# A change to a kernel

A Trainium2 kernel in raw Bass. Each change is traced through the code before it is run; then its result is given, and at the end why.

## The inputs

From the reference program:

~~~python
D_MODEL = 2048
BATCH = 1
SEQ = 256
DEPTH = 2
D_MIX = D_MODEL
HEAD_DIM = 128
N_HEADS_A = 8
N_HEADS_B = 8
D_A = N_HEADS_A * HEAD_DIM
D_B = N_HEADS_B * HEAD_DIM
IDX_HEADS = 16
IDX_DIM = 64
TOPK_MAX = 256
Q_BLOCK = 128
RET_CHUNK = 128
N_BUCKETS = 32
MAX_EXACT = 16
MAX_DISTANCE = 128
ROPE_BASE = 10000.0
EPS = 1e-6
IN_SIZES = (D_A, HEAD_DIM, HEAD_DIM, D_A, IDX_HEADS * IDX_DIM, IDX_DIM, IDX_HEADS, D_B, D_B, D_B, D_B)
N_IN = 2 * D_A + 2 * HEAD_DIM + IDX_HEADS * IDX_DIM + IDX_DIM + IDX_HEADS + 4 * D_B
DEPTH_2 = 1
PLE_DIM = 256
D_CONV = D_MODEL // 2
CONV_K = 3
D_REC = D_MODEL // 2
HG_HEAD_DIM = 128
HG_HEADS = D_REC // HG_HEAD_DIM
HG_VDIM = D_REC // HG_HEADS
CHUNK = 64
LB_FLOOR = 1e-30
IN_SPLITS = [D_CONV, D_CONV, D_CONV, D_CONV,
             D_REC, D_REC, D_REC, D_REC,
             D_MODEL, D_MODEL]
IN_COLS = sum(IN_SPLITS)
_drawn_inputs = setup_inputs
def setup_inputs(seed=0):
    out = dict(first_inputs(seed))
    for name, value in second_inputs(seed + 1).items():
        if name != "x":
            out[name + "_2"] = value
    return out
def setup_inputs(seed=0):
    import zlib
    import numpy as np
    out = dict(_drawn_inputs(seed))
    spreads = {}
    factors = {'q_norm_gain': 8.0,
     'k_norm_gain': 8.0,
     'ret_norm_gain': 4.968,
     'norm_mix_g_2': 4.236,
     'hg_norm_g_2': 64.0,
     'ple_norm_g_2': 64.0,
     'final_norm_g_2': 7.743,
     'p_2': 8.0,
     'w_ple_gate_2': 8.0,
     'w_ple_proj_2': 8.0}
    for name, (base, spread) in spreads.items():
        noise = np.random.default_rng([zlib.crc32(name.encode()), seed]).standard_normal(out[name].shape)
        drawn = base * np.exp(spread * noise) if base else spread * noise
        out[name] = __import__('jax').numpy.asarray(drawn.astype(out[name].dtype))
    for name, factor in factors.items():
        out[name] = (out[name] * factor).astype(out[name].dtype)
    return out
~~~

## The kernel

This version passes the check below. Parts that the changes do not touch are left out, as marked.

~~~python
from contextlib import ExitStack, contextmanager
import math
import numpy as np
import concourse.bass as bass
from concourse import mybir
F32 = mybir.dt.float32
F32R = mybir.dt.float32r
BF16 = mybir.dt.bfloat16
I32 = mybir.dt.int32
U8 = mybir.dt.uint8
ALU = mybir.AluOpType
ACT = mybir.ActivationFunctionType
# ... lines 13 to 94 left out
class Seen:
# ... lines 96 to 102 left out
    def ahead(self, n):
        v = self.next(n)
        self.n -= n
        return v
# ... lines 107 to 117 left out
def build(nc, x, c, positions, rel_bias, norm_gain, w_mod, b_mod, w_in, q_norm_gain, k_norm_gain, ret_norm_gain,
# ... lines 119 to 121 left out
    with ctx:
# ... lines 123 to 284 left out
        qt_ready = sem("qt_ready")
# ... lines 286 to 298 left out
        rs_ready = sem("rs_ready")
        rst_ready = sem("rst_ready")
        ret_out = sem("ret_out")
        ret_taken = sem("ret_taken")
        ret_var = sem("ret_var")
        ret_root = sem("ret_root")
        yb_ready = sem("yb_ready")
        act_acc = sem("act_acc")
        lb_stats = sem("lb_stats")
        lb_exp = sem("lb_exp")
        lbc_ready = sem("lbc_ready")
        hg_in = sem("hg_in")
        hg_turned = sem("hg_turned")
        hg_sig = sem("hg_sig")
        hg_f = sem("hg_f")
        hg_ln = sem("hg_ln")
        hg_w = sem("hg_w")
        hg_b = sem("hg_b")
        hg_d1 = sem("hg_d1")
        hg_d2 = sem("hg_d2")
        hg_x1 = sem("hg_x1")
        hg_x2 = sem("hg_x2")
        hg_rstd = sem("hg_rstd")
        hg_a = sem("hg_a")
        hg_at = sem("hg_at")
        hg_axr = sem("hg_axr")
        hg_o = sem("hg_o")
        hg_ss = sem("hg_ss")
        hg_y = sem("hg_y")
        cv_in = sem("cv_in")
        cv_turned = sem("cv_turned")
        cv_u = sem("cv_u")
        cv_pad = sem("cv_pad")
        cv_y = sem("cv_y")
        ya_hi = sem("ya_hi")
        ya_lo = sem("ya_lo")
        p_landed = sem("p_landed")
        fin_g = sem("fin_g")
        fin_ready = sem("fin_ready")
        s_out = sem("s_out")
        x_rows = x[0].rearrange("(m p) d -> p m d", p=P)
        out_rows = out[0].rearrange("(m p) d -> p m d", p=P)
        def ktiles(w):
            return w.rearrange("(k p) n -> p k n", p=P)
        wm = [ktiles(w_mod[l]) for l in range(DEPTH)]
        wi = [ktiles(w_in[l]) for l in range(DEPTH)]
        wo = [ktiles(w_out[l]) for l in range(DEPTH)]
        wi2 = ktiles(w_in_2[0])
        wa2, wb2, wo2 = ktiles(w_a_out_2[0]), ktiles(w_b_out_2[0]), ktiles(w_o_2[0])
        wg2, wp2 = ktiles(w_ple_gate_2[0]), ktiles(w_ple_proj_2[0])
        def full(w):
            return lambda j, col, n: w[:, 4 * j:4 * j + 4, ds(col, n)]
        def two(j, col, n):
            return (wb2 if j < 2 else wa2)[:, 4 * (j % 2):4 * (j % 2) + 4, ds(col, n)]
        REC, GATES = 4096, 8192
        W2_PARTS = [(REC, 2), (REC + 1024, 4), (REC + 3072, 2), (GATES, 8)]
        CG, BG, XA, ZA = 0, 1024, 2048, 3072
        CONV_PAIRS = [(CG, BG), (XA, ZA), (CG + CH, XA + CH), (BG + CH, ZA + CH)]
        def slots_of_chunks():
            plan, item, piece = [{}, {}], 0, 4 * 8
            for l in range(DEPTH):
                for k in range(NCH + 5):
                    rows, mods = [], {}
                    for j in range(4):
                        rows.append(item % RAW)
                        item += 1
                        if 2 * j + 1 in PIECES[l].get(k, ()):
                            mods[2 * j + 1] = piece // 4, piece % 4, item % RAW
                            item, piece = item + 1, piece + 1
                    plan[l][k] = rows, mods
                assert item % RAW == 0 and piece % 4 == 0
            return plan
        PLAN = slots_of_chunks()
        SUM_AT, TAKE_AT = {}, {}
        for l in range(DEPTH):
            for k in range(NCH + 5):
# ... lines 375 to 384 stand in the diff
        block = ctx.enter_context(nc.Block())
        @block.sync
        def _(sp):
            free = Seen(sp, raw_read)
            sp.dma_start(kst[:, :], consts).then_inc(s_const, 16)
            sp.dma_start(vcol[0:96, 0:P], b_mod.rearrange("l (k p) -> (l k) p", p=P)).then_inc(s_vec, 16)
            sp.dma_start(vcol[96:128, 0:P], norm_gain.rearrange("l (k p) -> (l k) p", p=P)).then_inc(s_vec, 16)
            for name, ap in (("c", c), ("norm_mix_g_2", norm_mix_g_2), ("hg_norm_g_2", hg_norm_g_2),
                             ("ple_norm_g_2", ple_norm_g_2), ("lb_param_2", lb_param_2),
                             ("ret_norm_gain", ret_norm_gain), ("q_norm_gain", q_norm_gain),
                             ("k_norm_gain", k_norm_gain)):
                o, k = V2[name]
                sp.dma_start(xn[o:o + k, 0, 0, :], ap.rearrange("l (k p) -> (l k) p", p=P)).then_inc(s_vec, 16)
            o, k = V2["conv_w_2"]
            sp.dma_start(xn[o:o + k, 0, 0, :], conv_w_2[0].rearrange("t (k p) -> (t k) p", p=P)).then_inc(s_vec, 16)
            sp.dma_start(scr[:, 5376:6016], levels.rearrange("p n t -> p (n t)")).then_inc(s_levels, 16)
            def pieces(src, col, n, width=CH, kts=4):
                for j in range(RAW):
                    sp.wait_ge(raw_read, free.next(2))
                    sp.dma_start(raw[:, j, 0:kts, 0:width], src(j, col, width)).then_inc(raw_landed[j], 16)
            with loop(sp, 8, {free: 8}) as i:
                pieces(full(wm[0]), i * CH, CH)
            def land(slot, src, width=CH):
                sp.wait_ge(raw_read, free.next(2))
                sp.dma_start(raw[:, slot, :, 0:width], src).then_inc(raw_landed[slot], 16)
            for l in range(DEPTH):
                for k, g in enumerate(CHUNKS + [NCH] + [0, 1, 2, 3]):
                    rows, mods = PLAN[l][k]
                    w, width = full(wi[l] if k <= NCH else wo[l]), TAIL if g == NCH else CH
                    for j in range(4):
                        land(rows[j], w(j, g * CH, width), width)
                        if 2 * j + 1 in mods:
                            n, q, slot = mods[2 * j + 1]
                            land(slot, full(wm[n // 12])(q, n % 12 * CH, CH))
            for col, n in W2_PARTS:
                with loop(sp, n, {free: 8}) as i:
                    pieces(full(wi2), col + i * CH, CH)
            for pair in CONV_PAIRS:
                for col in pair:
                    pieces(full(wi2), col, CH)
            with loop(sp, 4, {free: 8}) as i:
                pieces(two, i * CH, CH)
            with loop(sp, 4, {free: 8}) as i:
                pieces(full(wo2), i * CH, CH)
            with loop(sp, 4, {free: 8}) as i:
                pieces(full(wg2), i * CH, CH)
            for j in range(RAW):
                sp.wait_ge(raw_read, free.next(2))
                sp.dma_start(raw[:, j, 0:2, :], wp2[:, :, j * CH:(j + 1) * CH]).then_inc(raw_landed[j], 16)
            for m in range(M):
                sp.wait_ge(fin_ready, m + 1)
                sp.dma_start(out_rows[:, m, :], proj[:, m, 0:D]).then_inc(s_out, 16)
            sp.wait_ge(s_out, 16 * M)
        @block.tensor
        def _(pe):
            pe.sem_inc(split_used, SPL)
            pe.sem_inc(turned, 2)
            pe.sem_inc(mod_summed, 2)
            pe.sem_inc(qn_turned, 2)
            pe.sem_inc(hg_turned, 1)
            pe.sem_inc(cv_turned, 2)
            lo = Seen(pe, raw_read, 8)
            taken = Seen(pe, acc_taken)
            t_in, t_lo = Seen(pe, turn_in), Seen(pe, turn_lo)
            def gemm(turns, halves, group, width=CH, side=None, side_per=None, at=None, drain=True,
                     turning=None, turned_x=False, ready=None):
                def turn_pair(p):
                    for k in (2 * p, 2 * p + 1):
                        pe.wait_ge(turn_in, t_in.next())
                        pe.wait_ge(turn_lo, t_lo.next())
                        for m in range(M):
                            tr = pe.transpose(tps[:, k % 2, m * P:(m + 1) * P], xn[:, k % 2, m, :], ident)
                        tr.then_inc(turned, 1)
                assert turns == 1 or not at
                def body(t, first):
                    for x, (slot, kts) in enumerate(halves):
                        buf = x // group % 2
                        if ready and first:
                            ready(x)
                        if turned_x and first and x < 8:
                            t_lo.skip(2)
                            pe.wait_ge(turn_lo, t_lo.ahead(2))
                        if turning is not None and first and x < 8:
                            if x == 0 and turning == 0:
                                turn_pair(0)
                            if x < 7 and 2 * x + 2 >= turning:
                                turn_pair(x + 1)
                            if x == 7:
                                pe.wait_ge(turn_lo, t_lo.ahead(2))
                        if x % group == 0:
                            pe.wait_ge(acc_taken, taken.next())
                        pe.wait_ge(raw_read, lo.next())
                        for u, kt in enumerate(kts):
                            for m in range(M):
                                hi_m, lo_m = (a[:, kt, m * P:(m + 1) * P] for a in (ht_hi, ht_lo))
                                start, stop = x % group == 0 and u == 0, x % group == group - 1 and u == len(kts) - 1
                                o = acc[:, buf, m, 0:width]
                                pe.matmul(o, hi_m, w_hi[:, slot, u, 0:width], start=start, stop=False)
                                pe.matmul(o, hi_m, w_lo[:, slot, u, 0:width], start=False, stop=False)
                                mm = pe.matmul(o, lo_m, w_hi[:, slot, u, 0:width], start=False, stop=stop)
                        mm.then_inc(split_used, 1)
                        if at:
                            l, k = at[0], at[1] + x // 8
                            if x % 8 in PLAN[l][k][1]:
# ... lines 489 to 494 stand in the diff
                if drain:
                    pe.wait_ge(acc_taken, taken.ahead(2))
                per = {taken: len(halves) // group, lo: len(halves)}
                if turns == 1:
                    body(0, True)
                elif side or turning is not None:
                    body(0, True)
                    with loop(pe, turns - 1, {**per, **(side_per or {})}) as i:
                        body(i + 1, False)
                else:
                    with loop(pe, turns, per) as i:
                        body(i, False)
            def chunk_halves(n):
                return [(h % SPL, (2 * h, 2 * h + 1)) for h in range(8)] * n
            early = [0]
            def early_pair(p, source, wait):
                if p == 0:
                    early[0] = t_lo.n
                wait(p)
                for e in range(2):
                    pe.wait_ge(turn_lo, t_lo.ahead(0))
                    for m in range(M):
                        o = e * S + m * P
                        tr = pe.transpose(tps[:, p % 2, o:o + P], source(2 * p + e, m), ident)
                tr.then_inc(turned, 2)
                t_lo.skip(2)
            def early_side(at, source, wait):
                def side(t, x, first):
                    if at < x <= at + 6:
                        early_pair(x - at - 1, source, wait)
                return side
            def late_side(source, wait):
                def side(t, x, first):
                    if x == 3 or x == 4:
                        early_pair(x + 3, source, wait)
                return side
            def early_ready(x):
                if x < 8:
                    pe.wait_ge(turn_lo, early[0] + 2 * x + 4)
            def x_columns(k, m):
                return xres[:, m, k * P:(k + 1) * P]
            def turn(n):
                with loop(pe, n, {t_in: 2, t_lo: 2}):
                    for b in range(2):
                        pe.wait_ge(turn_in, t_in.next())
                        pe.wait_ge(turn_lo, t_lo.next())
                        for m in range(M):
                            tr = pe.transpose(tps[:, b, m * P:(m + 1) * P], xn[:, b, m, :], ident)
                        tr.then_inc(turned, 1)
            pe.wait_ge(s_vec, 16 * 11)
            pe.wait_ge(s_const, 16)
            pe.transpose(tps[:, 0, 0:P], vcol[:, 0:P], ident)
            pe.transpose(tps[:, 0, P:P + NV2], xn[0:NV2, 0, 0, :], ident[0:NV2, 0:NV2]).then_inc(vec_turned, 1)
            m_taken = Seen(pe, mod_taken)
            m_ready = Seen(pe, mod_ready)
            def mod_sums(src, b, parts=1):
                pe.wait_ge(mod_taken, m_taken.next())
                if parts == 1:
                    pe.wait_ge(mod_ready, m_ready.next())
                for j in range(4):
                    for e in range(parts):
                        mm = pe.matmul(tps[:, 1, j:j + 1], src[:, b, e, j * P:(j + 1) * P], ones,
                                       start=e == 0, stop=e == parts - 1)
                mm.then_inc(mod_summed, 1)
            def spread_keys(n):
                if n >= 2:
                    pe.wait_ge(spread_read, n - 1)
                w, g0 = (S, 2 * n) if n < 16 else (P, 4 * (n - 16))
                b_t = bucket_b[:, 0:S] if n < 16 else bucket_b[:, S:S + P]
                for e in range(CH // w):
                    at = P * (g0 + e)
                    mm = pe.matmul(key_cols[:, n % 2, e * w:(e + 1) * w], key_pick[:, at:at + P], b_t,
                                   start=True, stop=True)
                mm.then_inc(keys_spread, 1)
            def look_up(n):
                if n == 16:
# ... lines 571 to 606 left out
            qn, qtr, prb, ptr, yr = (Seen(pe, s) for s in (qn_ready, qt_ready, probs_ready, pt_ready, y_ready))
# ... lines 608 to 623 left out
            def index_start(t, x, first):
                if x == 12:
                    pe.wait_ge(acc_taken, taken.ahead(1))
# ... lines 627 to 651 left out
            def heads(t, x, first):
                if first and x == 0:
                    pe.wait_ge(kt_ready, ktt.next())
                    pe.wait_ge(mod_taken, m_taken.ahead(1))
                if x % 8 == 5:
                    pe.wait_ge(mod_taken, m_taken.ahead(1))
                for b in range(2):
# ... lines 659 to 663 left out
                    if x % 8 == 2:
                        pe.wait_ge(qt_ready, qtr.next())
# ... lines 666 to 681 left out
            def retention(l, u):
                p, n = u // 6, u % 6
                if u == 0 or u == 6:
                    pe.wait_ge(mod_taken, m_taken.ahead(1))
                for b in range(2):
# ... lines 687 to 694 left out
                    if n == 2:
                        if p == 0:
                            pe.wait_ge(y_ready, yr.ahead(2))
# ... lines 698 to 710 left out
            for l in range(DEPTH):
                pe.wait_ge(mod_taken, m_taken.ahead(1))
# ... lines 713 to 719 left out
                else:
                    gemm(2, chunk_halves(2), 8, side=heads, side_per={a: 4 for a in (qn, qtr, prb, ptr, yr)}, drain=False)
                gemm(1, chunk_halves(2), 8, at=(l, 12), side=lambda t, x, first: retention(l, x), drain=False)
                gemm(1, chunk_halves(1), 8, at=(l, 14), width=TAIL, side=lambda t, x, first: retention(l, 16 + x), drain=False)
                if l == 0:
                    pe.wait_ge(mod_taken, m_taken.ahead(1))
# ... lines 726 to 793 left out
            def conv_second(t, x, first):
                if x in (2, 3, 5, 6):
                    conv_turn((2, 3, 5, 6).index(x) % 2, gate=False)
                if 10 <= x < 14:
                    if x == 10:
                        pe.wait_ge(hg_y, 1 + NH)
                    for b in range(2):
                        col = 3072 + (2 * (x - 10) + b) * P
                        pe.wait_ge(cv_y, cy.ahead(1 + b))
# ... lines 803 to 806 left out
            def outputs_ready(x):
                if x < 4:
                    pe.wait_ge(turn_lo, t_lo.ahead(2) - 6 + 2 * x)
                else:
                    pe.wait_ge(ya_lo, 2 * x - 6)
            def last_gates(t, x, first):
                if first and (x == 1 or x == 3):
                    pe.wait_ge(turn_lo, t_lo.ahead(2))
# ... lines 815 to 847 left out
            pe.wait_ge(turn_lo, t_lo.ahead(2))
            gemm(1, [(j, (0, 1)) for j in range(4)], 1)
        @block.scalar
        def _(act):
# ... lines 852 to 869 left out
            def split(turns, nh, group, width=CH, halves=2, evac=None, side=None, side_per=None, at=None,
# ... lines 871 to 875 left out
                def body(t, first):
                    for x in range(nh):
                        j = x // halves % RAW
                        if at:
                            rows, mods = PLAN[at[0]][at[1] + x // 8]
                            j = rows[x % 8 // 2]
# ... lines 882 to 887 left out
                        if at and x % 8 in mods:
                            landed[mods[x % 8][2]].skip(16)
# ... lines 890 to 999 left out
            def to_proj(width=CH, func=ACT.Copy, base=0, step=CH, rows=False):
                def evac(g, b):
                    if rows:
# ... lines 1003 to 1006 left out
            for l in range(DEPTH):
# ... lines 1008 to 1057 left out
                def heads(t, x, first):
# ... lines 1059 to 1061 left out
                    if n == 4:
                        for b in range(2):
                            act.wait_ge(qn_turned, qnt.next())
                            act.activation(qt[:, b, :], tps[:, b, 0:S], ACT.Copy, scale=v2("q_norm_gain", l))\
                               .then_inc(qt_ready, 1)
# ... lines 1067 to 1169 left out
            for col, n in W2_PARTS:
                if col >= GATES:
                    evac = to_proj(func=ACT.Sigmoid, base=4096, rows=True)
                else:
                    evac = to_proj(func=ACT.Copy if col == REC + 1024 else ACT.Silu, base=col - REC, rows=True)
# ... lines 1175 to 1188 left out
                if x in (6, 9, 12, 15):
                    conv_in((x - 6) // 3 % 2)
            def conv_second(t, x, first):
                if x in (6, 7, 9, 10):
                    conv_in((6, 7, 9, 10).index(x) % 2)
                if x >= 14:
                    for k in (2 * x - 28, 2 * x - 27):
                        turn_tile(k, v2("hg_norm_g_2", k), None)
            def outputs(t, x, first):
                if first and x < 2:
                    for k in (2 * x + 4, 2 * x + 5):
                        turn_tile(k, v2("hg_norm_g_2", k), None)
                if first and x in (2, 3, 6, 7):
                    for k in range(2) if x == 2 else range(2, 4) if x == 3 else range(2 * x - 8, 2 * x - 6):
                        act.wait_ge(cv_y, 2 + (NH if k < 4 else NH - 4 + k + 1))
                        act.activation(ht_hi[:, NH + k, :], yp[:, k, :], ACT.Copy).then_inc(ya_hi, 1)
            def conv_evac(pair):
                def evac(g, b):
                    col = pair[g]
                    o = cg2[:, :, col:col + CH] if col < BG else proj[:, :, col - BG:col - BG + CH]
                    scaled_by_row(o, b, ACT.Silu if col >= ZA else ACT.Copy)
                return evac
            for pair, side in zip(CONV_PAIRS, (hgrn_end, None, conv_first, conv_second)):
                evac = conv_evac(pair)
                split(1, 16, 8, evac=evac, side=side, prior=prior, flush=False)
                prior = evac, 1
                ngroups += 2
            split(3, 8, 4, side=outputs, prior=prior)
            split(1, 8, 4, side=lambda t, x, first: early_tiles(x, 0, False))
            def last_inputs(t, x, first):
                early_tiles(x, None, True)
                if x == 10:
                    act.dma_start(proj[:, :, 6144:6400], p_2[0, 0].rearrange("(m p) d -> p m d", p=P))\
                       .then_inc(p_landed, 16)
                    act.dma_start(proj[:, 0, 4096:6144], final_norm_g_2.partition_broadcast(P)).then_inc(fin_g, 16)
            split(1, 16, 8, side=last_inputs)
            split(1, 16, 8, side=lambda t, x, first: early_tiles(x, 8, False, "ple_norm_g_2"))
            def gate_columns(t, x, first):
                early_tiles(x, None, True, "ple_norm_g_2")
                row_steps(x, lambda g: act.wait_ge(acc_taken, ngroups + 8 + g + 1), 3 * DEPTH + 2)
            def embedding_tiles(t, x, first):
                if x == 14:
                    early_pair(0)
            gate_first, gate_last = (to_proj(func=ACT.Sigmoid, base=a, rows=True) for a in (0, 2 * CH))
            split(1, 16, 8, evac=gate_first, side=gate_columns, flush=False)
            split(1, 16, 8, evac=gate_last, side=embedding_tiles, prior=(gate_first, 1), flush=False)
            split(1, 4, 1, halves=1, prior=(gate_last, 1))
            for g in range(4):
                act.wait_ge(x_ready, 2 + 8 + g + 1)
                row_squares(g, D)
            row_root()
        @block.vector
        def _(dve):
            dve.sem_inc(raw_read, 8)
            dve.sem_inc(mod_taken, 1)
            dve.sem_inc(turn_lo, 2)
            dve.sem_inc(dots_used, 2)
            dve.sem_inc(y_ready, 2)
            dve.sem_inc(logits_ready, 2)
            dve.sem_inc(yb_ready, 2)
            dve.sem_inc(hg_y, 1)
            dve.sem_inc(cv_y, 2)
            linked = Seen(dve, dve_link)
            def link(ins):
                ins.then_inc(dve_link, 1)
                dve.wait_ge(dve_link, linked.next())
            hi = Seen(dve, hi_ready)
            results = Seen(dve, split_used, SPL)
            t_hi, t_lo = Seen(dve, turn_hi), Seen(dve, turn_lo)
            def split(turns, nh, group, width=CH, halves=2, evac=None, side=None, side_per=None, at=None,
                      turning=None, scales=None, prior=None, flush=True):
                gb = nh // group
                def take(g, b):
                    dve.wait_ge(split_used, results.next(group))
                    evac(g, b)
                def body(t, first):
                    for x in range(nh):
                        j = x // halves % RAW
                        if at:
                            l, k = at[0], at[1] + x // 8
                            rows, mods = PLAN[l][k]
                            j = rows[x % 8 // 2]
                        dve.wait_ge(hi_ready, hi.next())
                        dve.tensor_tensor(w_lo[:, x % SPL, :, 0:width],
                                          raw[:, j, 2 * (x % halves):2 * (x % halves) + 2, 0:width],
                                          w_hi[:, x % SPL, :, 0:width].bitcast(F32), ALU.subtract).then_inc(raw_read, 1)
                        own.skip(1)
                        if turning is not None and first and turning <= 2 * x < 16:
                            for k in (2 * x, 2 * x + 1):
                                turn_tile(k, *(scales(k) if scales else (None, None)))
                        if x % halves == 0:
                            m_land[j].skip(16)
                        if at and (l, k, x % 8) in TAKES:
                            mod_take(TAKES[l, k, x % 8])
                        if at and x % 8 in mods:
                            n, q, slot = mods[x % 8]
                            mod_piece(home(n), n % 2, q, slot, one_sum=True)
                        if evac and x % group == min(3, group - 1) and not (first and x < group):
                            g = x // group - 1
                            take(t * gb + g, g % 2)
                        if first and prior and x == 3:
                            last, n, size = prior
                            dve.wait_ge(split_used, results.next(size))
                            last(n, n % 2)
                        if side:
                            side(t, x, first)
                body(0, True)
                if turns > 1:
                    per = {hi: nh, results: nh if evac else 0, **(side_per or {})}
                    if evac in owners:
                        per.update(owners[evac])
                    per.update({s: 16 * nh // (RAW * halves) for s in m_land})
                    per[own] = nh
                    with loop(dve, turns - 1, per) as i:
                        body(i + 1, False)
                if not evac:
                    results.skip(turns * nh)
                elif flush:
                    take(turns * gb - 1, (turns * gb - 1) % 2)
            owners = {}
            def turn_tile(k, scale, bias, in_place=False):
                dve.wait_ge(turn_hi, t_hi.next())
                b, h, o = k % 2, ht_hi[:, k, :].bitcast(F32), ht_lo[:, k, :]
                if bias is not None:
                    dve.wait_ge(turn_lo, t_lo.next())
                    src = xt(k) if in_place else tps[:, b, 0:S]
                    link(dve.tensor_scalar(ttmp2[:, b, :], src, scale, bias, ALU.mult, ALU.add))
                    r = dve.tensor_tensor(o, ttmp2[:, b, :], h, ALU.subtract)
                elif scale is not None:
                    r = dve.scalar_tensor_tensor(o, tps[:, b, 0:S], scale, h, ALU.mult, ALU.subtract)
                else:
                    r = dve.tensor_tensor(o, tps[:, b, 0:S], h, ALU.subtract)
                if bias is None:
                    t_lo.skip(1)
                r.then_inc(turn_lo, 1)
            def early_pair(p, gain=None):
                dve.wait_ge(turn_hi, t_hi.next(2))
                for e in range(2):
                    k = 2 * p + e
                    src, h, o = tps[:, p % 2, e * S:(e + 1) * S], ht_hi[:, k, :].bitcast(F32), ht_lo[:, k, :]
                    if gain:
                        r = dve.scalar_tensor_tensor(o, src, v2(gain, k), h, ALU.mult, ALU.subtract)
                    else:
                        r = dve.tensor_tensor(o, src, h, ALU.subtract)
                    t_lo.skip(1)
                    r.then_inc(turn_lo, 1)
            def early_tiles(x, begin, end, gain=None):
                if begin is not None and 5 <= x - begin < 8:
                    early_pair(x - begin - 5, gain)
                if end and x < 3:
                    early_pair(x + 3, gain)
                if end and (x == 7 or x == 8):
                    early_pair(x - 1, gain)
            dve.memset(rb_diag, 0.0).then_inc(rb_zeroed, 1)
            dve.wait_ge(s_pos, 48)
            dve.tensor_copy(prow, prow_i)
            link(dve.tensor_copy(pcol, pcol_i))
            for m in range(M):
                o, q = (slice(0, S), slice(0, S)) if m == 0 else (slice(S, 384), slice(P, S))
                r = dve.tensor_scalar(rel[:, o], prow[:, q], pcol[:, m:m + 1], None, ALU.subtract)
            link(r)
            r = dve.tensor_scalar(bucket, rel, 0.0, float(EXACT), ALU.max, ALU.min)
            for j in range(1, NB - EXACT):
                link(r)
                thr = math.ceil(EXACT * (MAXD / EXACT) ** (j / (NB - EXACT)))
                r = dve.scalar_tensor_tensor(bucket_b if j == NB - EXACT - 1 else bucket, rel, float(thr), bucket,
                                             ALU.is_ge, ALU.add)
            r.then_inc(buckets_ready, 1)
            dve.wait_ge(s_levels, 16)
            dve.tensor_copy(lvm[:, :, :], scr[:, 5376:6016].rearrange("p (n t) -> p n t", t=P))
            dve.wait_ge(vec_ready, 1)
            lp = v2("lb_param_2", 0, NH)
            dve.tensor_tensor(lb_t[:, 0, :], lp, lp, ALU.subtract).then_inc(lb_stats, 1)
            m_free, m_sum = Seen(dve, mod_summed), Seen(dve, mod_summed, 2)
            m_land = [Seen(dve, s) for s in raw_landed]
            own = Seen(dve, raw_read, 8)
            def mod_piece(to, b, q, slot, one_sum=False):
# ... lines 1366 to 1368 left out
                for u in range(2):
                    if q or u:
                        dve.wait_ge(raw_read, own.ahead(0))
# ... lines 1372 to 1380 left out
                if q == 3 and one_sum:
                    dve.wait_ge(raw_read, own.ahead(0))
                    dve.tensor_tensor(to[:, b, 0, :], to[:, b, 0, :], to[:, b, 1, :], ALU.add).then_inc(mod_ready, 1)
            def mod_take(cm):
                dve.wait_ge(mod_summed, m_sum.next())
                dve.tensor_tensor(modc[:, ds(cm * 4, 4)], tps[:, 1, 0:4], vcol[:, ds(V1["b_mod"][0] + cm * 4, 4)],
                                  ALU.add).then_inc(mod_taken, 1)
# ... lines 1388 to 1428 left out
            def mod_turn(i, first=False):
                for b in range(2):
                    for q in range(4):
                        mod_piece(macc, b, q, q)
                        if q == 1 and not (first and b == 0):
                            mod_take(2 * i + b - 1)
# ... lines 1435 to 1440 left out
            mod_take(7)
# ... lines 1442 to 1446 left out
            for l in range(DEPTH):
# ... lines 1448 to 1483 left out
                def norms_and_selection(t, x, first):
                    if x == 0 or x == 2:
                        index_sum(6 + x // 2)
                    if x == 2:
                        dve.wait_ge(dots_used, du.ahead(1))
# ... lines 1489 to 1501 left out
                        link(r)
                    if x == 4 + TOPK // 8:
                        dve.tensor_scalar(mb, idx, -3.2e38, -1e30, ALU.is_ge, ALU.mult).then_inc(sel_ready, 1)
                    if x == 13:
                        dve.wait_ge(acc_taken, accs.next())
                        squares(0, 4)
                    if x == 14:
                        scales(0, 4)
                def outputs(col):
                    for b in range(2):
                        dve.wait_ge(probs_ready, prb.next())
                        link(dve.reciprocal(st[:, 52 + 2 * b:54 + 2 * b], st[:, 48 + 2 * b:50 + 2 * b]))
                        dve.wait_ge(heads_out, ho.next())
                        for m in range(M):
                            g = proj[:, m, ds(col + b * HD, HD)]
                            r = dve.scalar_tensor_tensor(g, sps[:, b, m * P:(m + 1) * P], st[:, 52 + 2 * b + m:53 + 2 * b + m],
                                                         g, ALU.mult, ALU.mult)
                        r.then_inc(y_ready, 1)
                def heads(t, x, first):
                    if x % 8 == 3 and not (first and x < 8):
                        outputs(t * (-4 * HD) + (GA + (4 if x > 8 else 10) * HD))
                    if x % 8 == 6:
                        for b in range(2):
                            dve.wait_ge(scores_ready, sc.next())
                            dve.wait_ge(lb_ready, lbr.next())
                            link(dve.scalar_tensor_tensor(lg[:, b, :], sps[:, b, 0:384], SCALE, lb_s[:, b, :],
                                                          ALU.mult, ALU.add))
                            dve.tensor_reduce(st[:, 44 + 2 * b:45 + 2 * b], lg[:, b, 0:P], AX, ALU.max, negate=True)\
                               .then_inc(logits_ready, 1)
                            dve.tensor_reduce(st[:, 45 + 2 * b:46 + 2 * b], lg[:, b, P:384], AX, ALU.max, negate=True)\
                               .then_inc(max_ready, 1)
                def retention(u):
                    if u % 6 == 0 and u >= 6:
                        for b in range(2):
                            dve.wait_ge(rs_ready, rsr.next())
                            k = C_KG + 2 * (u // 6 - 1) + b
                            dve.scalar_tensor_tensor(rst[:, b, 0:S], sps[:, b, 0:S], kst[:, k:k + 1], maskt,
                                                     ALU.mult, ALU.mult)
                            dve.scalar_tensor_tensor(rst[:, b, S:S + P], sps[:, b, S:S + P], kst[:, k + NH:k + NH + 1],
                                                     maskt[:, 0:P], ALU.mult, ALU.mult).then_inc(rst_ready, 1)
                    if u % 6 == 2 and u >= 8:
                        for b in range(2):
                            dve.wait_ge(ret_taken, rtk.next())
                            for m in range(M):
                                r = dve.bn_stats(bns[:, 2 * b + m, :], ro[:, b, m, :])
                        link(r)
                        dve.sem_inc(dve_passed, 1)
                        for n in range(4):
                            r = dve.bn_aggr(mv[:, n, :], bns[:, n, :])
                        r.then_inc(ret_var, 1)
                    if u % 6 == 4 and u >= 10:
                        dve.wait_ge(ret_root, rrt.next())
                        link(dve.reciprocal(st[:, 4:8], st[:, 0:4]))
                        for n in range(4):
                            col = VB + (2 * (u // 6 - 1) + n // 2) * HD
                            r = dve.tensor_scalar(proj[:, n % 2, col:col + HD], ro[:, n // 2, n % 2, :], mv[:, n, 0:1],
                                                  st[:, 4 + n:5 + n], ALU.subtract, ALU.mult)
                        r.then_inc(yb_ready, 2)
                split(1, 16, 8, at=(l, 0), turning=0, scales=of_layer(l))
                if l == 0:
                    dve.wait_ge(s_const, 16)
                    angles()
                    lower_bound()
                split(1, 16, 8, at=(l, 2))
                link(dve.memset(idx, 0.0))
                split(1, 16, 8, at=(l, 4), side=index)
                split(1, 16, 8, at=(l, 6), side=norms_and_selection)
                dve.wait_ge(ga_ready, gar.next())
                if l == 0:
                    split(1, 16, 8, at=(l, 8), side=heads)
                    split(1, 16, 8, at=(l, 10), side=lambda t, x, first: heads(1, x, False))
                else:
                    split(2, 16, 8, side=heads, side_per={sc: 4, lbr: 4, prb: 4, ho: 4, linked: 8})
                def last_outputs(t, x, first):
                    if x == 0:
                        outputs(GA + 2 * HD)
# ... lines 1578 to 1585 stand in the diff
                def gated(g, b):
                    dve.wait_ge(gate_bc, 16 * (l + 1))
                    dve.wait_ge(x_ready, xfree.next())
                    dve.tensor_tensor(proj[:, 1, b * 1024:(b + 1) * 1024].rearrange("p (m n) -> p m n", m=M),
                                      acc[:, b, :, :],
                                      proj[:, 0, ds(g * CH, CH)].unsqueeze(1).broadcast_to([P, M, CH]),
                                      ALU.mult).then_inc(acc_taken, 1)
                owners[gated] = {xfree: 2}
                def last_pair(t, x, first):
                    if first and x == 0:
                        retention(26)
                    if first and x == 1:
                        retention(28)
                if l == 0:
                    split(1, 16, 8, evac=gated, at=(l, 15), side=last_pair, turning=0, scales=of_outputs(l), flush=False)
                    split(1, 16, 8, evac=lambda g, b: gated(g + 2, b), at=(l, 17), prior=(gated, 1, 8))
                    mod_take(TAKES[l, 19, 3])
                else:
                    split(1, 16, 8, evac=gated, side=last_pair, turning=0, scales=of_outputs(l), flush=False)
                    split(1, 16, 8, evac=lambda g, b: gated(g + 2, b), prior=(gated, 1, 8), flush=False,
                          side=lambda t, x, first: early_tiles(x, 8, False, "norm_mix_g_2"))
                accs.skip(4)
            prior = (gated, 3, 8)
            def first_columns(t, x, first):
                early_tiles(x, None, True, "norm_mix_g_2")
                row_steps(x)
            hsg, hln, hwr, har, hrt = (Seen(dve, s) for s in (hg_sig, hg_ln, hg_w, hg_a, hg_rstd))
            bsc = hb.rearrange("p (m t) -> p m t", m=M)
            lfs = hs[:, 0:S].rearrange("p (m t) -> p m t", m=M)
            def hgrn_merge():
                dve.wait_ge(hg_a, har.next())
                for r in range(5):
                    dve.sem_inc(dve_passed, 1)
                    src = (sps[:, r // 2, r % 2 * S:(r % 2 + 1) * S] if r < 4 else tps[:, 1, 0:S])\
                        .rearrange("p (m t) -> p m t", m=M)
                    o = dve.copy_predicated(hat, lvm[:, r, :].unsqueeze(1).broadcast_to([P, M, P]), src)
                    if r < 4:
                        link(o)
                o.then_inc(hg_at, 1)
            def hgrn_y(g):
                dve.wait_ge(hg_rstd, hrt.next())
                for m in range(M):
                    og = proj[:, m, ds(3072 + g * HD, HD)]
                    r = dve.scalar_tensor_tensor(og, tps[:, 1, S + m * P:S + (m + 1) * P], st[:, 4 + m:5 + m], og,
                                                 ALU.mult, ALU.mult)
                r.then_inc(hg_y, 1)
            def hgrn_products(w, part):
                wk, hq = wks[w], hqs[w]
                if part == 0:
                    dve.wait_ge(hg_w, hwr.next())
                for _, first_half, second, mid in level_views(wk, hq, range(4) if part == 0 else range(4, LEVELS)):
                    dve.tensor_tensor(second[0], second[0], second[1], ALU.mult)
                if part:
                    dve.tensor_tensor(wk[:, LEVELS, P:S], wk[:, LEVELS, P:S], hq[:, P:S], ALU.mult).then_inc(hg_x2, 1)
            def hgrn(t, x, first):
                g, n, c = 2 * t + x // 8, x % 8, x // 8
                begin = first and x < 8
                wk = wks[c]
                if n == 0 and not first:
                    hgrn_merge()
                if (n == 1 or n == 2) and not begin:
                    hgrn_products(1 - c, n - 1)
                if n == 4 and not first:
                    hgrn_y(g - 2)
                if n == 5:
                    dve.wait_ge(hg_sig, hsg.next())
                    one_lb, floor = lbc[:, ds(g, 1)], lbc[:, ds(NH + g, 1)]
                    dve.tensor_scalar(hks[c], hks[c], one_lb, None, ALU.mult)
                    link(dve.tensor_scalar(hb, hs[:, 0:S], one_lb, floor, ALU.mult, ALU.add))
                    dve.tensor_scalar(hs[:, 0:S], hb, 2.0 ** -60, None, ALU.max)
                    dve.tensor_scalar(hs[:, S:2 * S], hb, 2.0 ** -60, 2.0 ** 60, ALU.min, ALU.mult).then_inc(hg_f, 1)
                if n == 6:
                    dve.wait_ge(hg_ln, hln.next())
                    link(dve.tensor_tensor(hs[:, 0:S], hs[:, 0:S], hs[:, S:2 * S], ALU.add))
                    for m in range(M):
                        r = dve.tensor_tensor_scan(bsc[:, m, :], ones128, lfs[:, m, :], 0.0, ALU.mult, ALU.add)
# ... lines 1662 to 1777 left out
        def _(pool):
# ... lines 1779 to 1807 left out
            for l in range(DEPTH):
# ... lines 1809 to 1812 left out
                pool.wait_ge(turned, xfree.ahead(2))
# ... lines 1814 to 1841 left out
                pool.wait_ge(qn_turned, qnf.ahead(2))
# ... lines 1843 to 1946 left out
~~~

## The check

Each version is built for the chip and then run in the instruction-level simulator with its race detector on. The run must end, and the outputs must be finite and agree with the reference within bounds. A version can fail by a data race, a semaphore race, a deadlock, NaN or inf, wrong values, a read of memory that it has not written, or a refusal by the build. The simulator fills memory that was never written with NaN and refuses most reads of bytes that still belong to an earlier tile.

## Change 1, to the kernel above

~~~diff
--- before.py
+++ after.py
@@ -375,10 +375,12 @@
                 for x, (n, q, slot) in PLAN[l][k][1].items():
                     if q == 3:
                         SUM_AT[n], TAKE_AT[n] = (l, k, 7), (l, k + 1, 3)
-                        if 8 <= k < 12:
-                            SUM_AT[n], TAKE_AT[n] = (l, k + 1, 3), (l, k + 1, 4)
+                        if 8 <= k < 11:
+                            SUM_AT[n], TAKE_AT[n] = (l, k + 1, 1), (l, k + 1, 5)
+                        if k == 11:
+                            SUM_AT[n], TAKE_AT[n] = (l, 12, 3), (l, 12, 7)
                         if k == 13:
-                            SUM_AT[n], TAKE_AT[n] = (l, 14, 5), (l, 14, 8)
+                            SUM_AT[n], TAKE_AT[n] = (l, 14, 5), (l, 15, 1)
         SUMS, TAKES = ({v: n for n, v in d.items()} for d in (SUM_AT, TAKE_AT))
         def home(n):
             return macc_h if 8 + 5 <= n < 8 + 8 else macc
@@ -489,6 +491,8 @@
                                 lo.skip(2)
                             if (l, k, x % 8) in SUMS:
                                 n = SUMS[l, k, x % 8]
+                                if 8 <= k < 12:
+                                    pe.wait_ge(qt_ready, qtr.ahead(2))
                                 mod_sums(home(n), n % 2)
                         if side:
                             side(t, x, first)
@@ -1578,8 +1582,6 @@
                     retention(x)
                 split(1, 16, 8, at=(l, 12), side=last_outputs)
                 split(1, 8, 8, at=(l, 14), width=TAIL, side=lambda t, x, first: retention(16 + x))
-                if l == 0:
-                    mod_take(TAKES[l, 14, 8])
                 retention(24)
                 accs.skip(8)
                 gar.skip(1)
~~~

### Trace

1. Hunks in order.
- Plan: for q == 3 pieces of k 8..10 the sum moves from (l, k+1, 3) to (l, k+1, 1) and the take from x 4 to x 5. For k == 11 the sum stays at (l, 12, 3) and the take moves from x 4 to x 7. For k == 13 the sum stays at (l, 14, 5) and the take moves from (l, 14, 8) to (l, 15, 1).
- PE `gemm`: a wait on `qt_ready`, `qtr.ahead(2)`, before sums in chunks 8..11. The sums write `tps[:, 1, 0:4]`.
- DVE: the explicit `mod_take(TAKES[l, 14, 8])` after the chunk 14 split is removed. It read `tps[:, 1, 0:4]`, wrote `modc` and raised `mod_taken`.

2. Counting of `mod_taken`. DVE starts with `dve.sem_inc(mod_taken, 1)` and adds 1 per `mod_take`. PE advances `m_taken` once per `mod_sums`. After s sums `m_taken.ahead(1)` is s + 1, reached only when all s sums have been taken. Every such PE wait therefore means that no sum is outstanding.

3. Heads, chunks 9..11. Does the sum at x == 1 overwrite a query transpose still being read? ACT reads `tps[:, b, 0:S]` and raises `qt_ready` once for each b. PE consumes two per chunk at `x % 8 == 2`, so at x == 1 `ahead(2)` is this chunk's pair. The wait covers those reads, if their transposes were issued by then. Their issue point and the probability transposes lie in omitted lines, so that part stays open.

4. Take at x == 5 there. PE's side at `x % 8 == 5` waits `m_taken.ahead(1)`. DVE runs `tensor_tensor` for x 5, then `mod_take`, before its own side. PE's matmuls of x 5 need only that `raw_read`, and the take needs only the sum at x 1. DVE's earlier `outputs` at x 3 already preceded a take that PE awaited at 5. No cycle appears in the printed lines. Tps writes by PE between x 1 and x 5, if any, are unprinted.

5. Chunk 12: sum at u = 3, take at DVE x = 7, PE guard at u == 6. DVE needs `hi_ready` for x 7 and must first finish `retention(6)`, which waits `rs_ready`. Whether PE issues that product before its u == 6 guard is in omitted lines. The guard still orders the take before later PE writes to the bank. Open, not a finding.

6. Chunk 14, layer 0. A q == 3 piece at k == 13 exists there: the passing code looks up `TAKES[l, 14, 8]` for l == 0. PE does the sum in x == 5 of `gemm(1, chunk_halves(1), 8, at=(l, 14), ...)`. Straight after that gemm stands `if l == 0: pe.wait_ge(mod_taken, m_taken.ahead(1))`. By step 2 it cannot pass until that very sum is taken. Who takes it now?

7. DVE after the chunk 14 split runs `retention(24)` and reaches `split(1, 16, 8, evac=gated, at=(l, 15), side=last_pair, turning=0, ...)`. The take is keyed (0, 15, 1), so it lies in body step x = 1. At x = 0 the condition `turning <= 2 * x < 16` is 0 <= 0 < 16, so `turn_tile(0)` and `turn_tile(1)` run first. Each begins with `dve.wait_ge(turn_hi, t_hi.next())`. At x = 1, `turn_tile(2)` and `turn_tile(3)` also precede the `TAKES` test in program order.

8. Can `turn_hi` arrive while PE is blocked? The high part belongs to tiles whose source is `tps[:, b, 0:S]`; DVE subtracts `ht_hi[:, k, :]` from it. PE produces those transposes in `turn_pair(0)`, called at x == 0 when `turning == 0`, in the chunk 15 gemm. That gemm comes after the blocking wait. No printed gemm for chunks 12 or 14 has `turning`; their side is retention. The initial `pe.sem_inc(turned, 2)` is only start credit and puts no data in `tps`. The ACT side is unprinted, but it needs the transposes to form the high parts.

9. Does any other take release PE? Takes before it account for earlier sums only, and the removed line was the only one between the sum and chunk 15. DVE executes its program in order, and the Trainium skill's PSUM page gives strict FIFO for VectorE, so the x = 1 take cannot pass the x = 0 tile. The cycle is PE on `mod_taken`, DVE on `turn_hi`, then ACT on PE's transposes.

10. Weighing. Steps 3 to 5 leave unseen orders that are at most possible faults. Step 7 is certain on every schedule in layer 0: the take was moved behind work that needs PE past its wait. The forecast is a deadlock at the entry to the chunk 15 output projection.

Verdict before the run: it deadlocks (chance of passing: 4 in 100).

### Result

The version deadlocked.

~~~text
DeadlockException: Deadlock detected!
simulate(): machine quiescent with 10 timeline(s) still parked — deadlock:
  Core 0: DVE waits for PE, PE waits for DVE.
  The program has branches, so an instruction said to be still to come may never run.
  Core 0: DVE is stuck at I-12751 (TensorTensor, kernel.py:1390): mod_summed (Sem121) is 10 and must be >= 11. PE I-1471 (Matmult, kernel.py:560) would add 1, but comes 127 instructions after I-1334, where PE is stuck; 15 more instructions would add to it.
  Core 0: PE is stuck at I-1334 (EventSemaphore, just before kernel.py:484): turn_lo (Sem150) is 14 and must be >= 16. DVE I-12758 (TensorTensor, kernel.py:1320) would add 1, but comes 4 instructions after I-12751, where DVE is stuck; 109 more instructions would add to it.
  Core 0: PL is stuck at I-15892 (EventSemaphore, just before kernel.py:1817): acc_taken (Sem115) is 2 and must be >= 5. ACT I-10131 (Activation, kernel.py:1008) would add 1, but comes 2 instructions after I-10127, where ACT is stuck; 75 more instructions would add to it.
  Core 0: ACT is stuck at I-10127 (Activation, kernel.py:889): split_used (Sem114) is 10 and must be >= 11. PE I-1346 (Matmult, k
~~~

## Trying a fix

DVE waits in `mod_take` for `mod_summed` 11: the credit of 2 plus nine sums, while eight exist. `turn_lo` 14 is the credit of 2 plus twelve tiles, so DVE stands at x 5 of chunk 0. There `for k in (2 * x, 2 * x + 1)` leaves k at 11, and the `TAKES` test reads (0, 11, 5), a key that the change created by moving that take to x 5. PE waits for `turn_lo` 16, two tiles later, before that sum. The ACT line is cut. The tile loop must not rebind k; moving only that key would leave the trap, which also hides (0, 15, 1) behind k 3. Even read correctly, that take closes the cycle of steps 6 to 9, so it must return before `retention(24)`.

~~~diff
--- before.py
+++ after.py
@@ -381,5 +381,5 @@
                             SUM_AT[n], TAKE_AT[n] = (l, 12, 3), (l, 12, 7)
                         if k == 13:
-                            SUM_AT[n], TAKE_AT[n] = (l, 14, 5), (l, 15, 1)
+                            SUM_AT[n], TAKE_AT[n] = (l, 14, 5), (l, 14, 8)
         SUMS, TAKES = ({v: n for n, v in d.items()} for d in (SUM_AT, TAKE_AT))
         def home(n):
@@ -1279,6 +1279,6 @@
                         own.skip(1)
                         if turning is not None and first and turning <= 2 * x < 16:
-                            for k in (2 * x, 2 * x + 1):
-                                turn_tile(k, *(scales(k) if scales else (None, None)))
+                            for tile in (2 * x, 2 * x + 1):
+                                turn_tile(tile, *(scales(tile) if scales else (None, None)))
                         if x % halves == 0:
                             m_land[j].skip(16)
@@ -1583,4 +1583,6 @@
                 split(1, 16, 8, at=(l, 12), side=last_outputs)
                 split(1, 8, 8, at=(l, 14), width=TAIL, side=lambda t, x, first: retention(16 + x))
+                if l == 0:
+                    mod_take(TAKES[l, 14, 8])
                 retention(24)
                 accs.skip(8)
~~~

With k left at the chunk number, the early take is gone, and the chunk 14 take again precedes everything that needs PE past its wait. The sums and takes moved in chunks 10 to 12 now run for the first time. The `qt_ready` wait at x 1 closes a cycle if the query transposes are issued in that same side or later, and the take at x 7 needs `retention(6)` to finish without PE's u 6 work. Both seem likely to hold, but rest on left-out lines. Chance of passing: 77 in 100.

The patched version passed the check.

The run confirms that the premature take was the fault met, and that the takes and sums kept in chunks 10 to 12 hold, on which the forecast guessed at left-out lines; it was not run on a chip. The patch cures the fault and gives up the move into chunk 15. Rename and restored take ran only together. "so it must return before `retention(24)`" claims more than was shown: the cycle asks only that the take precede chunk 15's tiles, and whether it could stand after `retention(24)` depends on left-out lines.

## Why change 1 failed

Python's loop variable outlives its loop, so the lookup after the tile loop uses whatever that loop left in `k`; the rule comes from the code. In the passing kernel the takes sat at positions 3, 4 and 8. The rebound `k` is 7 at x = 3 and 9 at x = 4; evidently neither made a hit, though `PIECES` is not printed. The second fault's rule: a take that PE awaits must precede, in DVE's order, work that needs PE past that wait. The emitted waits form a cycle, so a chip would hang too; the Trainium skill's page "Debugging Trainium Hangs" names unsatisfiable semaphore waits as a cause.

The trace in hindsight. The forecast of a deadlock was right, but by a wrong cause and place: the stop is in chunk 0, not at "the entry to the chunk 15 output projection" (step 10). Step 7's "so it lies in body step x = 1" is false: the lookup there is (0, 3, 1) and misses. Step 9's "the x = 1 take" is false for the same reason. Step 10's "Step 7 is certain on every schedule in layer 0" is false too: DVE never reaches chunk 15, where the rebound `k` would make it skip the take. Step 4 found no cycle and did not try its new key against chunk 0.

The second fault, PE's `mod_taken` wait against DVE's `turn_hi` wait, is inferred, since PE's chunk 15 gemm and ACT's part are left out, and no run showed it; the patched version lacks it, since its take again comes before chunk 15. Steps 3 to 5 rested partly on left-out lines. The patched version keeps what they examined, and its pass shows no deadlock or race there under the check.

To carry over. When a change adds keys to a schedule table, check the value each lookup variable holds at the lookup, inner loops that rebind it included, and test the new keys in every split that performs the lookup, not only the one they are meant for.
